# A change to a kernel

A Trainium2 kernel in Tile for eight cores. Each change is traced through the code before it is run; then its result is given, and at the end why.

## The inputs

From the reference program:

~~~python
D_MODEL = 2048
BATCH = 1
SEQ = 256
DEPTH = 2
N_MIXERS = 2
SSD_EXPAND = 2
D_INNER = SSD_EXPAND * D_MODEL
HEAD_DIM = 64
N_HEADS = D_INNER // HEAD_DIM
N_GROUPS = 8
HEADS_PER_GROUP = N_HEADS // N_GROUPS
D_STATE = 128
CONV_WIDTH = 5
CHUNK = 128
D_BC = N_GROUPS * D_STATE
D_XBC = D_INNER + 2 * D_BC
D_IN_PROJ = D_INNER + D_XBC + 2 * N_HEADS
DT_MIN = 1e-3
DT_MAX = 1e-1
A_INIT_MIN = 1.0
A_INIT_MAX = 16.0
POOL_WINDOWS = (2, 4, 8, 16)
N_POOL_GROUPS = len(POOL_WINDOWS)
POOL_GROUP_DIM = D_MODEL // N_POOL_GROUPS
D_FF = 4 * D_MODEL
DEEPNORM_ALPHA = (2.0 * DEPTH) ** 0.25
DEEPNORM_BETA = (8.0 * DEPTH) ** -0.25
LN_EPS = 1e-5
RMS_EPS = 1e-5
N_SSD_LAYERS = (DEPTH + 1) // 2
N_POOL_LAYERS = DEPTH // 2
kernel_name = "bidir_ssd_pool_hybrid_deepnorm"
~~~

The reference program's inputs, by name, type and shape, before any split over the cores:

~~~text
x: bfloat16 [1, 256, 2048]
ssd_in_proj: bfloat16 [1, 2048, 10368]
ssd_conv_w: bfloat16 [1, 5, 1, 6144]
ssd_conv_b: bfloat16 [1, 6144]
ssd_dt_bias: bfloat16 [1, 2, 64]
ssd_A_log: bfloat16 [1, 2, 64]
ssd_D: bfloat16 [1, 64]
ssd_norm_w: bfloat16 [1, 4096]
ssd_out_proj: bfloat16 [1, 4096, 2048]
pool_w: bfloat16 [1, 4, 512, 512]
pool_b: bfloat16 [1, 4, 512]
pool_scale: bfloat16 [1, 2048]
mlp_w1: bfloat16 [2, 2048, 8192]
mlp_w2: bfloat16 [2, 8192, 2048]
ln_mix_g: bfloat16 [2, 2048]
ln_mix_b: bfloat16 [2, 2048]
ln_ffn_g: bfloat16 [2, 2048]
ln_ffn_b: bfloat16 [2, 2048]
~~~

## The kernel

This version passes the check below.

~~~python
import heapq
import numpy as np
import ml_dtypes
import concourse.bass as bass
from concourse import mybir
BF = mybir.dt.bfloat16
F32 = mybir.dt.float32
ALU = mybir.AluOpType
AF = mybir.ActivationFunctionType
ET = mybir.EngineType
ALPHA = 4.0 ** 0.25
GR = [list(range(8))]
EIGHT = ("core_a", "core_b", "hbm")
FOUR = ("core_a", "core_b")
P0 = [0, 104, 192, 256]
P1 = [0, 96, 184, 256]
def input_shard_spec():
    return {
        "ssd_out_proj": (None, EIGHT, None),
        "ssd_norm_w": (None, EIGHT),
        "ssd_D": (None, EIGHT),
        "mlp_w1": (None, None, EIGHT),
        "mlp_w2": (None, EIGHT, None),
        "pool_w": (None, FOUR, "hbm", None),
        "pool_b": (None, FOUR, None),
        "pool_scale": (None, FOUR),
    }
def _tables():
    p = np.arange(128)
    com = np.zeros((128, 148), np.float32)
    for h in range(8):
        com[h, (h % 2) * 64 : (h % 2) * 64 + 64] = 1.0
        com[h, 128 + h // 2] = 1.0
    for j in range(3):
        for dh in range(16):
            com[16 * j + dh, 132 + dh] = 1.0
            com[64 + 16 * j + dh, 132 + dh] = 1.0
    nch = len(P0) - 1
    per = np.zeros((8, 128, 80 + nch * 256), np.float32)
    t = np.arange(256)
    for g in range(8):
        for d in range(2):
            for h in range(8):
                per[g, d * 64 + g * 8 + h, 32 + d * 8 + h] = 1.0
        win = (2, 4, 8, 16)[g // 2]
        lo = np.clip(t - win // 2, 0, 256)
        hi = np.clip(t - win // 2 + win, 0, 256)
        band = np.zeros((256, 256))
        for tt in range(256):
            band[lo[tt] : hi[tt], tt] = 1.0 / (hi[tt] - lo[tt])
            band[tt, tt] -= 1.0
        for c in range(nch):
            n = P0[c + 1] - P0[c]
            per[g, 0:n, 80 + c * 256 : 80 + (c + 1) * 256] = band[P0[c] : P0[c + 1], :]
            per[g, n, 80 + c * 256 + P1[c] : 80 + c * 256 + P1[c + 1]] = 1.0
    return com.astype(ml_dtypes.bfloat16), per.astype(ml_dtypes.bfloat16)
class Stream:
    def __init__(self):
        self.t, self.d, self.q, self.n, self.held = 0.0, 0.0, [], 0, {}
    def spend(self, count, cols):
        self.t += count * max(26.0, cols / 1.95)
        self.poll()
    def work(self, ns, after=250):
        self.d = max(self.d, self.t + after) + ns
    def push(self, gen, at):
        heapq.heappush(self.q, (at, self.n, gen))
        self.n += 1
    def spawn(self, gen):
        self.step(gen)
        return gen
    def step(self, gen):
        try:
            wait = next(gen)
        except StopIteration:
            return
        if isinstance(wait, str):
            self.held[wait] = gen
        else:
            self.push(gen, (max(self.t, self.d) if isinstance(wait, tuple) else self.t) + np.sum(wait))
    def fire(self, name):
        self.step(self.held.pop(name))
    def poll(self):
        while self.q and self.q[0][0] <= self.t:
            self.step(heapq.heappop(self.q)[2])
    def until(self, done):
        while not done():
            at, _, gen = heapq.heappop(self.q)
            while self.t + 220 < at:
                self.idle()
                self.t += 220
            self.t = max(self.t, at)
            self.step(gen)
def kernel(tc, ins, outs):
    nc = tc.nc
    with tc.sbuf_pool(name="sb", bufs=1) as P, tc.psum_pool(name="ps", bufs=7) as PS:
        with tc.manual_schedule(engines={ET.PE, ET.Activation, ET.DVE}):
            _body(tc, nc, ins, outs, P, PS)
def _body(tc, nc, ins, outs, P, PS):
    V, S, G, PE = nc.vector, nc.scalar, nc.gpsimd, nc.tensor
    com_np, per_np = _tables()
    com_d = nc.inline_tensor(com_np, name="com_tab")
    per_d = nc.inline_tensor(per_np, name="per_tab")
    st = Stream()
    early = tc.sbuf_pool(name="early", bufs=1)
    EP = early.__enter__()
    def bank(dt=F32):
        return PS.tile([128, 512 if dt == F32 else 1024], dt, tag="b", name="b")
    tiny = P.tile([128, 1], F32, name="tiny")
    warm = P.tile([128, 128], BF, name="warm")
    V.memset(warm[:], 0.0)
    ones1 = P.tile([128, 256], BF, name="ones1")
    V.memset(ones1[:], 1.0)
    onesln = P.tile([128, 128], BF, name="onesln")
    V.memset(onesln[:], 1.0 / 2048.0)
    ident = P.tile([128, 128], BF, name="ident")
    G.affine_select(
        out=ident[:], in_=ones1[:, 0:128], compare_op=ALU.is_equal, fill=0.0, base=0, pattern=[[1, 128]],
        channel_multiplier=-1,
    )
    masks = P.tile([128, 2, 128], BF, name="masks")
    G.affine_select(
        out=masks[:, 0, :], in_=warm[:, 0:128], compare_op=ALU.is_ge, fill=-1e30, base=0, pattern=[[1, 128]],
        channel_multiplier=-1,
    )
    G.affine_select(
        out=masks[:, 1, :], in_=warm[:, 0:128], compare_op=ALU.is_ge, fill=-1e30, base=0, pattern=[[-1, 128]],
        channel_multiplier=1,
    )
    corner = P.tile([128, 128], BF, name="corner")
    G.affine_select(
        out=corner[:], in_=warm[:], compare_op=ALU.not_equal, fill=0.5, base=-254, pattern=[[1, 128]],
        channel_multiplier=1,
    )
    xin = P.tile([128, 4096], BF, tag="rt", bufs=1, name="xin")[:].rearrange("p (t f) -> p t f", t=2)
    xd = ins["x"][0, :, :].rearrange("(t p) f -> p t f", p=128)
    pid_s = nc.sync.partition_id()
    nc.scalar.dma_start(out=xin[:, :, 0:1024], in_=xd[:, :, 0:1024])
    S.activation(out=tiny[:], in_=ones1[:, 0:1], func=AF.Exp)
    pid_v = nc.vector.partition_id()
    wv = ins["ssd_in_proj"][0, :, :].rearrange("(k p) f -> p k f", p=128)
    def wtile():
        return P.tile([128, 8192], BF, tag="w", bufs=8, name="w")
    wxs = wtile()
    wxs3 = wxs[:].rearrange("p (k f) -> p k f", k=16)
    for hh in range(4):
        nc.sync.dma_start(
            out=wxs3[:, hh * 4 : hh * 4 + 4, :], in_=wv[:, hh * 4 : hh * 4 + 4, bass.ds(pid_s * 512 + 4096, 512)]
        )
        if hh == 0:
            nc.sync.dma_start(out=xin[:, :, 1024:2048], in_=xd[:, :, 1024:2048])
    cw = EP.tile([6, 768], BF, name="cw")
    for src, dst in ((ins["ssd_conv_w"][0, :, 0, :], cw[0:5, :]), (ins["ssd_conv_b"], cw[5:6, :])):
        nc.sync.dma_start(out=dst[:, 0:512], in_=src[:, bass.ds(pid_s * 512, 512)])
        nc.sync.dma_start(out=dst[:, 512:640], in_=src[:, bass.ds(pid_s * 128 + 4096, 128)])
        nc.sync.dma_start(out=dst[:, 640:768], in_=src[:, bass.ds(pid_s * 128 + 5120, 128)])
    wz = wtile()
    wz3 = wz[:].rearrange("p (j k f) -> p j k f", j=2, k=16)
    def wz_load(jj):
        for hh in range(2):
            nc.sync.dma_start(
                out=wz3[:, jj, hh * 8 : hh * 8 + 8, :],
                in_=wv[:, hh * 8 : hh * 8 + 8, bass.ds(pid_s * 512 + jj * 256, 256)],
            )
    pt = P.tile([128, per_np.shape[2]], BF, name="pt")
    com = P.tile([128, 148], BF, name="com")
    G.dma_start(out=com[:], in_=com_d[:, :])
    pr = EP.tile([16, 128], BF, name="pr")
    G.memset(pr[:], 0.0)
    G.dma_start(out=pr[0:1, :], in_=ins["ssd_dt_bias"][:, :, :].rearrange("a d h -> a (d h)"))
    G.dma_start(out=pr[1:2, :], in_=ins["ssd_A_log"][:, :, :].rearrange("a d h -> a (d h)"))
    G.dma_start(out=pr[2:6, :], in_=ins["ssd_norm_w"][0, :].rearrange("(j c) -> j c", c=128))
    G.dma_start(out=pr[6:7, 0:8], in_=ins["ssd_D"][:, :])
    psr = P.tile([128, 512], BF, name="psr")
    G.dma_start(out=psr[0:127, :], in_=ins["pool_scale"][0:1, :].to_broadcast([127, 512]))
    G.dma_start(out=psr[127:128, :], in_=ins["pool_b"][0, 0, :].rearrange("(a f) -> a f", a=1))
    e2, j4, m16 = com[:, 0:128], com[:, 128:132], com[:, 132:148]
    selw = pt[:, 0:80]
    band = pt[:, 80:].rearrange("p (c f) -> p c f", f=256)
    lnr = EP.tile([128, 128], BF, name="lnr")
    for a, nm in enumerate(("ln_mix_g", "ln_mix_b", "ln_ffn_g", "ln_ffn_b")):
        G.dma_start(out=lnr[a * 32 : a * 32 + 32, :], in_=ins[nm][:, :].rearrange("i (k p) -> (i k) p", p=128))
    wsm = wtile()
    wdt = wsm[:, 0:2048].rearrange("p (k f) -> p k f", k=16)
    wbc = wsm[:, 2048:6144].rearrange("p (k n f) -> p k n f", k=16, n=2)
    nc.sync.dma_start(out=wdt, in_=wv[:, :, 10240:10368])
    wz_load(0)
    nc.sync.dma_start(out=wbc[:, :, 0, :], in_=wv[:, :, bass.ds(pid_s * 128 + 8192, 128)])
    nc.sync.dma_start(out=wbc[:, :, 1, :], in_=wv[:, :, bass.ds(pid_s * 128 + 9216, 128)])
    nc.sync.dma_start(out=pt[:], in_=per_d[bass.ds(pid_s, 1), :, :].rearrange("a p f -> (a p) f"))
    wz_load(1)
    wo = wtile()
    wo3 = wo[:].rearrange("p (j f) -> p j f", j=4)
    wod = ins["ssd_out_proj"][0, :, :].rearrange("(j p) f -> p j f", p=128)
    for hh in range(4):
        nc.sync.dma_start(out=wo3[:, hh, :], in_=wod[:, hh, :])
    W1, W2, paced = [], [], []
    def load(w3, wd, big):
        nk, nf = w3.shape[1], w3.shape[2]
        rows, cols = (4096 // nf, nf) if big else (2 if nf < 1024 else 1, min(nf, 1024))
        for o in range(0, nk, rows):
            for f in range(0, nf, cols):
                one = nc.sync.dma_start(out=w3[:, o : o + rows, f : f + cols], in_=wd[:, o : o + rows, f : f + cols])
                if len(paced) >= 5:
                    tc.add_manual_dep(
                        one.ins, paced[-(2 if len(paced) < 32 else 3)].ins.name,
                        mybir.DependencyInfo(mybir.DependencyClass.Sync, mybir.DependencyReason.DATA),
                        reason="paced weights",
                    )
                paced.append(one)
    pw = P.tile([128, 2, 512], BF, name="pw")
    for i in range(2):
        for lst, nm, nk in ((W1, "mlp_w1", 8), (W2, "mlp_w2", 4)):
            wd = ins[nm][i, :, :].rearrange("(k p) f -> p k f", p=128)
            tiles = []
            for o in range(2):
                w3 = wtile()[:].rearrange("p (k f) -> p k f", k=nk)
                load(w3, wd[:, o * nk : (o + 1) * nk, :], (i, nk) == (0, 8))
                tiles.append(w3)
            lst.append(tiles)
        if i == 0:
            load(pw[:], ins["pool_w"][0, 0, :, :].rearrange("(k p) f -> p k f", p=128), False)
    identf = P.tile([128, 128], F32, name="identf")
    G.tensor_copy(identf[:], ident[:])
    nhalf = P.tile([128, 2], F32, name="nhalf")
    G.memset(nhalf[:], -0.5)
    fs = EP.tile([112, 256], BF, name="fs")
    G.memset(fs[:], 1.0)
    lc = P.tile([112, 256], BF, name="lc")
    G.memset(lc[:], 1.0)
    xp = EP.tile([128, 6, 260], BF, name="xp")
    G.memset(xp[:, :, 0:2], 0.0)
    G.memset(xp[:, :, 258:260], 0.0)
    m16f = EP.tile([112, 16], F32, name="m16f")
    V.tensor_copy(m16f[:], m16[0:112, :])
    mm16 = EP.tile([112, 16, 128], BF, name="mm16")
    for dh in range(16):
        G.tensor_scalar(
            out=mm16[:, dh, :], in0=ones1[0:112, 0:128], scalar1=m16f[:, dh : dh + 1], scalar2=None, op0=ALU.mult
        )
    wb = PS.tile([128, 512], F32, tag="idle", bufs=1, name="wb")
    def idle():
        PE.matmul(
            wb[:].rearrange("p (a f) -> p a f", a=4), lhsT=warm[:], rhs=warm[:].unsqueeze(1).to_broadcast([128, 4, 128]),
            start=True, stop=True,
        )
    st.idle = idle
    for _ in range(9):
        idle()
    xT = P.tile([128, 16, 256], BF, name="xT")
    for hh in range(2):
        for t in range(2):
            b = bank(BF)
            for k in range(8):
                o = hh * 1024 + k * 128
                PE.transpose(b[:, k * 128 : (k + 1) * 128], xin[:, t, o : o + 128], ident[:])
            dst = xT[:, hh * 8 : hh * 8 + 8, t * 128 : (t + 1) * 128]
            (V.tensor_copy if t == 0 else S.copy)(dst, b[:].rearrange("p (k f) -> p k f", k=8))
    act = P.tile([128, 6, 256], BF, name="act")
    xsb = [bank() for _ in range(4)]
    def xs_mm(k0, k1):
        for k in range(k0, k1):
            for j in range(4):
                PE.matmul(
                    xsb[j][:, 0:256], lhsT=wxs3[:, k, j * 128 : (j + 1) * 128], rhs=xT[:, k, :],
                    start=k == 0, stop=k == 15,
                )
    xs_mm(0, 16)
    for j in range(4):
        (S.copy if j % 2 == 0 else V.tensor_copy)(xp[:, j, 2:258], xsb[j][:, 0:256])
    zs = P.tile([128, 4, 256], BF, name="zs")
    zw = P.tile([128, 4, 256], BF, name="zw")
    def z_mm(j, c0, c1):
        b = bank()
        cs, n = slice(c0 * 128, c1 * 128), (c1 - c0) * 128
        for k in range(16):
            PE.matmul(
                b[:, 0:n], lhsT=wz3[:, j // 2, k, (j % 2) * 128 : (j % 2) * 128 + 128], rhs=xT[:, k, cs],
                start=k == 0, stop=k == 15,
            )
        st.spend(16, n)
        th = P.tile([128, 256], BF, tag="zth", bufs=2, name="zth")
        S.activation(out=th[:, 0:n], in_=b[:, 0:n], func=AF.Tanh, scale=0.5)
        V.scalar_tensor_tensor(out=zs[:, j, cs], in0=th[:, 0:n], scalar=1.0, in1=b[:, 0:n], op0=ALU.add, op1=ALU.mult)
        V.tensor_scalar(out=zw[:, j, cs], in0=zs[:, j, cs], scalar1=normw[:, j : j + 1], scalar2=None, op0=ALU.mult)
    pc = bank(BF)
    for j in range(6):
        PE.transpose(pc[:, j * 8 : j * 8 + 6], cw[0:6, j * 128 : (j + 1) * 128], ident[0:6, 0:6])
    PE.transpose(pc[:, 64:80], pr[0:16, :], ident[0:16, 0:16])
    pcol = P.tile([128, 80], F32, name="pcol")
    V.tensor_copy(
        pcol[:, 0:48].rearrange("p (j k) -> p j k", k=8)[:, :, 0:6],
        pc[:, 0:48].rearrange("p (j k) -> p j k", k=8)[:, :, 0:6],
    )
    V.tensor_copy(pcol[:, 64:80], pc[:, 64:80])
    dtb, alog, normw, dcol = pcol[:, 64:65], pcol[:, 65:66], pcol[:, 66:70], pcol[:, 70:71]
    nega = P.tile([128, 1], F32, name="nega")
    S.activation(out=nega[:], in_=alog, func=AF.Exp)
    V.tensor_scalar(out=nega[:], in0=nega[:], scalar1=-1.0, scalar2=None, op0=ALU.mult)
    dm = EP.tile([8, 4], BF, name="dm")
    V.tensor_scalar(out=dm[:], in0=j4[0:8, :], scalar1=dcol[0:8, :], scalar2=None, op0=ALU.mult)
    diag = EP.tile([128, 6, 6, 128], BF, name="diag")
    ddiag = P.tile([128, 4, 128], BF, name="ddiag")
    def dbuild(j):
        for k in range(6):
            (V if j < 4 else G).tensor_scalar(
                out=diag[:, j, k, :], in0=ident[:], scalar1=pcol[:, j * 8 + k : j * 8 + k + 1], scalar2=0.5,
                op0=ALU.mult, op1=ALU.mult,
            )
    dbuild(4)
    dbuild(5)
    dps = bank()
    for k in range(16):
        PE.matmul(dps[:, 0:256], lhsT=wdt[:, k, :], rhs=xT[:, k, :], start=k == 0, stop=k == 15)
    def f32t(name):
        return EP.tile([128, 256], F32, name=name)
    ab, dt = f32t("ab"), f32t("dt")
    S.activation(out=ab[:], in_=dps[:, 0:256], func=AF.Abs, bias=dtb)
    V.tensor_scalar(out=dt[:], in0=dps[:, 0:256], scalar1=dtb, scalar2=0.0, op0=ALU.add, op1=ALU.max)
    S.activation(out=ab[:], in_=ab[:], func=AF.Exp, scale=-1.0)
    dbuild(0)
    dbuild(1)
    S.activation(out=ab[:], in_=ab[:], func=AF.Ln, bias=1.0)
    V.tensor_tensor(out=dt[:], in0=dt[:], in1=ab[:], op=ALU.add)
    da, fc, lnd = f32t("da"), f32t("fc"), f32t("lnd")
    V.tensor_scalar(out=lnd[:], in0=dt[:], scalar1=1e-38, scalar2=None, op0=ALU.max)
    S.activation(out=lnd[:], in_=lnd[:], func=AF.Ln)
    V.tensor_scalar(out=da[:], in0=dt[:], scalar1=nega[:], scalar2=None, op0=ALU.mult)
    V.tensor_tensor_scan(out=fc[:], data0=ones1[:], data1=da[:], initial=0.0, op0=ALU.mult, op1=ALU.add)
    tot = EP.tile([128, 1], F32, name="tot")
    V.tensor_copy(tot[64:128, :], fc[64:128, 255:256])
    V.tensor_tensor(out=fc[64:128, :], in0=da[64:128, :], in1=fc[64:128, :], op=ALU.subtract)
    V.tensor_scalar(out=fc[64:128, :], in0=fc[64:128, :], scalar1=tot[64:128, :], scalar2=None, op0=ALU.add)
    V.tensor_tensor(out=lnd[:], in0=lnd[:], in1=fc[:], op=ALU.subtract)
    splits = []
    for E, src in ((V, fc), (G, lnd)):
        his = []
        for j in range(3):
            h = EP.tile([128, 256], BF, tag="split", bufs=6, name="split")
            E.tensor_copy(h[:], src[:])
            if j < 2:
                E.tensor_tensor(out=src[:], in0=src[:], in1=h[:], op=ALU.subtract)
            his.append(h)
        splits.append(his)
    z_mm(0, 0, 2)
    z_mm(1, 0, 2)
    dpd = bank()
    PE.matmul(dpd[:, 0:4], lhsT=e2[0:8, :], rhs=dm[:], start=True, stop=True)
    dexp = P.tile([128, 4], F32, name="dexp")
    V.tensor_copy(dexp[:], dpd[:, 0:4])
    for j in range(4):
        G.tensor_scalar(out=ddiag[:, j, :], in0=ident[:], scalar1=dexp[:, j : j + 1], scalar2=None, op0=ALU.mult)
    def conv(js):
        cb = bank()
        for n, j in enumerate(js):
            o = cb[:, n * 256 : (n + 1) * 256]
            PE.matmul(o, lhsT=diag[:, j, 5, :], rhs=ones1[:], start=True, stop=False)
            for k in range(5):
                PE.matmul(o, lhsT=diag[:, j, k, :], rhs=xp[:, j, k : k + 256], start=False, stop=k == 4)
        th = EP.tile([128, 512], BF, tag="th", bufs=2, name="th")
        S.activation(out=th[:], in_=cb[:], func=AF.Tanh)
        V.scalar_tensor_tensor(
            out=act[:, js[0] : js[0] + 2, :].rearrange("p n f -> p (n f)"), in0=th[:], scalar=1.0, in1=cb[:],
            op0=ALU.add, op1=ALU.mult,
        )
    bb = bank()
    def bc_mm(n):
        o = bb[:, n * 256 : (n + 1) * 256]
        for k in range(16):
            PE.matmul(o, lhsT=wbc[:, k, n, :], rhs=xT[:, k, :], start=k == 0, stop=k == 15)
        S.copy(xp[:, 4 + n, 2:258], o)
    bc_mm(0)
    dbuild(2)
    dbuild(3)
    conv((0, 1))
    bc_mm(1)
    fps = bank()
    for j in range(3):
        o = 32 - 16 * j
        PE.matmul(fps[0:48, 0:256], lhsT=selw[:, o : o + 48], rhs=splits[0][j][:], start=j == 0, stop=j == 2)
    V.tensor_copy(fs[0:48, :], fps[0:48, 0:256])
    rt = P.tile([128, 4096], BF, tag="rt", bufs=1, name="rt")[0:112, :].rearrange("p (d f) -> p d f", d=16)
    def rbuild(c):
        cs = slice(c * 128, (c + 1) * 128)
        V.tensor_tensor(
            out=rt[:, :, cs], in0=fs[:, cs].unsqueeze(1).to_broadcast([112, 16, 128]), in1=mm16[:], op=ALU.mult
        )
    rbuild(0)
    conv((2, 3))
    for j in range(3):
        o = 32 - 16 * j
        PE.matmul(fps[64:112, 256:512], lhsT=selw[:, o : o + 48], rhs=splits[1][j][:], start=j == 0, stop=j == 2)
    S.copy(lc[64:112, :], fps[64:112, 256:512])
    conv((4, 5))
    xr = P.tile([128, 2, 512], BF, name="xr")
    xps = bank(BF)
    for s in range(2):
        for j in range(4):
            PE.transpose(xps[:, s * 512 + j * 128 : s * 512 + (j + 1) * 128], act[:, j, s * 128 : (s + 1) * 128], ident[:])
    V.tensor_copy(xr[:].rearrange("p s f -> p (s f)"), xps[:])
    gs = P.tile([128, 2, 256], BF, name="gs")
    def scores():
        gps = bank()
        for s in range(2):
            PE.matmul(
                gps[:, s * 256 : (s + 1) * 256], lhsT=act[:, 4, s * 128 : (s + 1) * 128], rhs=act[:, 5, :],
                start=True, stop=True,
            )
        S.copy(gs[:].rearrange("p s f -> p (s f)"), gps[:])
    lnp = bank(BF)
    PE.transpose(lnp[:, 0:128], lnr[:], ident[:])
    lnc = P.tile([128, 4, 2, 16], F32, name="lnc")
    V.tensor_copy(lnc[:].rearrange("p a i k -> p (a i k)"), lnp[:, 0:128])
    def decay(d, s, c, hg):
        b = bank()
        v = b[:].rearrange("p (h m) -> p h m", h=4)
        dh = d * 8 + hg * 4
        PE.matmul(
            v, lhsT=lc[:, s * 128 : (s + 1) * 128], rhs=rt[:, dh : dh + 4, c * 128 : (c + 1) * 128],
            start=True, stop=s != c,
        )
        if s == c:
            PE.matmul(
                v, lhsT=ident[:], rhs=masks[:, d : d + 1, :].to_broadcast([128, 4, 128]), start=False, stop=True
            )
        e = P.tile([128, 4, 128], BF, tag="e", bufs=8, name="e")
        S.activation(out=e[:].rearrange("p h m -> p (h m)"), in_=b[:], func=AF.Exp)
        return e
    def gmul(e, s, c):
        V.tensor_tensor(
            out=e[:], in0=e[:], in1=gs[:, s : s + 1, c * 128 : (c + 1) * 128].to_broadcast([128, 4, 128]), op=ALU.mult
        )
    def decays(c, between=None):
        wd, wf, es = [], [], []
        for hg in range(2):
            es.append((decay(0, c, c, hg), decay(1, c, c, hg), decay(c ^ 1, c ^ 1, c, hg)))
            if hg == 0 and between:
                between()
        for ef, eb, eo in es:
            V.tensor_tensor(out=ef[:], in0=ef[:], in1=eb[:], op=ALU.add)
            gmul(ef, c, c)
            gmul(eo, c ^ 1, c)
            wd.append(ef)
            wf.append(eo)
        st.spend(10, 512)
        return wd, wf
    gy = P.tile([128, 4, 256], BF, name="gy")
    rs = P.tile([128, 256], F32, name="rs")
    rdone = []
    def y_mm(c, ws):
        wd, wf = ws
        b = bank()
        cs = slice(c * 128, (c + 1) * 128)
        for j in range(4):
            PE.matmul(
                b[:, j * 128 : (j + 1) * 128], lhsT=ddiag[:, j, :], rhs=act[:, j, cs], start=True, stop=False,
                skip_group_check=True,
            )
            for hh in range(2):
                h = 2 * j + hh
                o = b[hh * 64 : hh * 64 + 64, j * 128 : (j + 1) * 128]
                PE.matmul(
                    o, lhsT=xr[:, c, h * 64 : (h + 1) * 64], rhs=wd[h // 4][:, h % 4, :], start=False, stop=False,
                    skip_group_check=True,
                )
                PE.matmul(
                    o, lhsT=xr[:, c ^ 1, h * 64 : (h + 1) * 64], rhs=wf[h // 4][:, h % 4, :], start=False, stop=True,
                    skip_group_check=True,
                )
        st.spend(20, 128)
        b4 = b[:].rearrange("p (j f) -> p j f", j=4)
        yd = P.tile([128, 4, 128], BF, tag="yt", bufs=2, name="yd")
        if c == 1:
            V.tensor_tensor(out=gy[:, :, cs], in0=b4, in1=zw[:, :, cs], op=ALU.mult)
        V.tensor_tensor(out=yd[:], in0=b4, in1=zs[:, :, cs], op=ALU.mult)
        if c == 0:
            V.tensor_tensor(out=gy[:, :, cs], in0=b4, in1=zw[:, :, cs], op=ALU.mult)
        sq = P.tile([128, 4, 128], BF, tag="yt", bufs=2, name="sq")
        S.activation(out=sq[:], in_=yd[:], func=AF.Square)
        return sq
    def rms(c, sq):
        yield 1500
        b = bank()
        for j in range(4):
            PE.matmul(b[:, 0:1], lhsT=sq[:, j, :], rhs=ones1[:, 0:1], start=j == 0, stop=j == 3)
        ms = P.tile([128, 1], F32, tag="ms", bufs=2, name="ms")
        V.tensor_scalar(out=ms[:], in0=b[:, 0:1], scalar1=1.0 / 512, scalar2=4e-5, op0=ALU.mult, op1=ALU.add)
        G.tensor_tensor(out=ms[:], in0=ms[:], in1=nhalf[:, 0:1], op=ALU.pow)
        yield 1500
        b = bank()
        PE.matmul(b[:, 0:128], lhsT=ms[:].to_broadcast([128, 128]), rhs=identf[:], start=True, stop=True)
        S.copy(rs[:, c * 128 : (c + 1) * 128], b[:, 0:128])
        rdone.append(c)
    turn = [0]
    def exchange(*pairs, **kw):
        turn[0] += 1
        with tc.collective(
            replica_groups=GR, shared_outs=[d for d, _ in pairs], sems=len(pairs), stream=f"s{turn[0] % 4}"
        ) as cc:
            for (dst, src), sem in zip(pairs, cc.sems):
                inc = cc.remote_dma_broadcast_einops(dst, src, remote_sem=sem, **kw)
                cc.wait_inc(sem, inc, acquire=[dst])
    A2A = dict(rearrange="R p S f -> S p R f")
    def newpart(tk):
        return LP.tile([128, 2, 8, 8, tk], BF, tag="part", bufs=2, name="part")
    def quarter(part, d4):
        return part[:, d4 // 2, :, d4 % 2 * 4 : d4 % 2 * 4 + 4, :].rearrange("p s d t -> p d s t")
    def scatter(part, tk):
        recv = LP.tile([128, 2, 8, 8 * tk], BF, tag="recv", bufs=2, name="recv")
        exchange(*((recv[:, h], part[:, h].rearrange("p s d t -> p s (d t)")) for h in range(2)), **A2A)
        return recv
    def reduce8(recv, tk, onto=None):
        b = onto or bank()
        F = 16 * tk
        for r in range(8):
            PE.matmul(
                b[:, 0:F].rearrange("p (h f) -> p h f", h=2), lhsT=ident[:], rhs=recv[:, :, r, :],
                start=r == 0 and not onto, stop=r == 7,
            )
        st.spend(8, F)
        return b
    def bc_t(ap, tk):
        return ap.unsqueeze(1).to_broadcast([128, 16, tk])
    def bc_d(ap, tk):
        return ap.unsqueeze(2).to_broadcast([128, 16, tk])
    def norm(b, res, tk, a, i, own):
        F = 16 * tk
        u = LP.tile([128, 16, tk], F32, tag="u", bufs=2, name="u")
        shp = dict(k=2) if len(res.shape) == 4 else None
        uo = u[:].rearrange("p (r k) t -> p r k t", k=2) if shp else u[:]
        bi = b[:, 0:F].rearrange("p (r k t) -> p r k t", k=2, t=tk) if shp else b[:, 0:F].rearrange("p (d t) -> p d t", t=tk)
        V.scalar_tensor_tensor(out=uo, in0=res, scalar=ALPHA, in1=bi, op0=ALU.mult, op1=ALU.add)
        us = LP.tile([128, 2, 16, tk], BF, tag="us", bufs=2, name="us")
        V.tensor_tensor(out=us[:, 1, :, :], in0=u[:], in1=u[:], op=ALU.mult)
        V.tensor_copy(us[:, 0, :, :], u[:])
        st.work(850)
        yield (250,)
        sp = bank()
        for d in range(16):
            PE.matmul(sp[:, 0 : 2 * tk], lhsT=onesln[:], rhs=us[:, :, d, :], start=d == 0, stop=d == 15)
        st.spend(16, 2 * tk)
        yield 200
        vr = LP.tile([128, tk], F32, tag="vr", bufs=2, name="vr")
        V.tensor_copy(vr[:], sp[:, 0:tk])
        V.tensor_tensor(out=u[:], in0=u[:], in1=bc_t(vr[:], tk), op=ALU.subtract)
        V.tensor_tensor(out=vr[:], in0=vr[:], in1=vr[:], op=ALU.mult)
        V.tensor_tensor(out=vr[:], in0=sp[:, tk : 2 * tk], in1=vr[:], op=ALU.subtract)
        V.tensor_scalar(out=vr[:], in0=vr[:], scalar1=0.0, scalar2=1e-5, op0=ALU.max, op1=ALU.add)
        V.tensor_tensor(out=u[:], in0=u[:], in1=bc_d(lnc[:, a, i, :], tk), op=ALU.mult)
        st.work(1150, 0)
        yield (-350,)
        S.activation(out=vr[:], in_=vr[:], func=AF.Sqrt)
        st.work(1000, 0)
        V.reciprocal(vr[:], vr[:])
        V.tensor_tensor(out=u[:], in0=u[:], in1=bc_t(vr[:], tk), op=ALU.mult)
        V.tensor_tensor(out=own[:], in0=u[:], in1=bc_d(lnc[:, a + 1, i, :], tk), op=ALU.add)
    def norm_fast(b, tk, a, i, own):
        F = 16 * tk
        bv = b[:, 0:F].rearrange("p (d t) -> p d t", t=tk)
        us = LP.tile([128, 2, 16, tk], BF, tag="us", bufs=2, name="us")
        u = LP.tile([128, 16, tk], F32, tag="u", bufs=2, name="u")
        V.tensor_copy(us[:, 0], bv)
        S.activation(out=us[:, 1], in_=bv, func=AF.Square)
        yield 400
        sp = bank()
        for d in range(16):
            PE.matmul(sp[:, 0 : 2 * tk], lhsT=onesln[:], rhs=us[:, :, d, :], start=d == 0, stop=d == 15)
        vr = LP.tile([128, tk], F32, tag="vr", bufs=2, name="vr")
        mv = LP.tile([128, tk], F32, tag="mv", bufs=1, name="mv")
        S.activation(out=vr[:], in_=sp[:, 0:tk], func=AF.Square)
        V.tensor_copy(mv[:], sp[:, 0:tk])
        V.tensor_tensor(out=u[:], in0=bv, in1=bc_t(mv[:], tk), op=ALU.subtract)
        V.tensor_tensor(out=vr[:], in0=sp[:, tk : 2 * tk], in1=vr[:], op=ALU.subtract)
        V.tensor_scalar(out=vr[:], in0=vr[:], scalar1=0.0, scalar2=1e-5, op0=ALU.max, op1=ALU.add)
        S.activation(out=vr[:], in_=vr[:], func=AF.Sqrt)
        V.tensor_tensor(out=u[:], in0=u[:], in1=bc_d(lnc[:, a, i, :], tk), op=ALU.mult)
        V.reciprocal(vr[:], vr[:])
        for h in range(2):
            V.tensor_tensor(
                out=u[:, h * 8 : h * 8 + 8], in0=u[:, h * 8 : h * 8 + 8],
                in1=vr[:].unsqueeze(1).to_broadcast([128, 8, tk]), op=ALU.mult,
            )
        for h in range(2):
            V.tensor_tensor(
                out=own[:, h * 8 : h * 8 + 8], in0=u[:, h * 8 : h * 8 + 8],
                in1=lnc[:, a + 1, i, h * 8 : h * 8 + 8].unsqueeze(2).to_broadcast([128, 8, tk]), op=ALU.add,
            )
        yield 2000
    def newown(tk):
        return LP.tile([128, 16, tk], BF, tag="own", bufs=4, name="own")
    def gather(own, tk):
        every = LP.tile([128, 8, 16, tk], BF, tag="every", bufs=2, name="every")
        exchange((every[:], own[:]), repeat="R p d t -> S p R d t")
        return every
    RSW, AGW = 3000, 2300
    np_ = len(P0) - 1
    ev = {}
    own1 = {}
    def chain_mix0(i, part, a, tk):
        recv = scatter(part, tk)
        yield "first" if i == 0 else RSW + 2400
        b = reduce8(recv, tk)
        own = newown(tk)
        yield from norm(b, xT[:, :, bass.ds(pid_v * tk + a, tk)], tk, 0, 0, own)
        own1[0, i] = own
        e = gather(own, tk)
        yield (AGW,)
        ev[0, i] = e
    def mlp(L, i, n, tk):
        every = ev[L, i]
        hT = LP.tile([128, 8, n], BF, tag="hT", bufs=2, name="hT")
        for mm in range(2):
            b = bank()
            for m in range(4):
                mf = (mm * 4 + m) * 128
                for k in range(16):
                    PE.matmul(
                        b[:, m * n : (m + 1) * n], lhsT=W1[L][k // 8][:, k % 8, mf : mf + 128],
                        rhs=every[:, :, k, :], start=k == 0, stop=k == 15,
                    )
                    if k % 4 == 3:
                        st.spend(4, n)
            r = LP.tile([128, 4 * n], BF, tag="r", bufs=2, name="r")
            S.activation(out=r[:], in_=b[:, 0 : 4 * n], func=AF.Relu)
            S.activation(out=hT[:, mm * 4 : mm * 4 + 4, :].rearrange("p m f -> p (m f)"), in_=r[:], func=AF.Square)
        part = newpart(tk)
        bs = [None] * 4
        def half(d4, m0, m1, q, first):
            d = d4 * 4 + q
            for m in range(m0, m1):
                PE.matmul(
                    bs[d4][:, q * n : (q + 1) * n], lhsT=W2[L][m // 4][:, m % 4, d * 128 : (d + 1) * 128],
                    rhs=hT[:, m, :], start=m == 0 and first, stop=m == 7, skip_group_check=True,
                )
            st.spend(m1 - m0, n)
        def evac(d4):
            S.copy(
                quarter(part, d4),
                bs[d4][:, 0 : 4 * n].rearrange("p (d s t) -> p d s t", d=4, s=8),
            )
        for d4 in range(2):
            bs[d4] = bank()
            for q in range(4):
                half(d4, 0, 4, q, q == 0)
        for d4 in range(2):
            for q in range(4):
                half(d4, 4, 8, q, False)
            evac(d4)
        for d4 in range(2, 4):
            bs[d4] = bank()
            for q in range(4):
                half(d4, 0, 4, q, True)
                half(d4, 4, 8, q, False)
            evac(d4)
        return part
    def out_proj(a, n, tk):
        part = newpart(tk)
        c = (a + n - 1) // 128
        todo = []
        def flush():
            for d4, b in todo:
                V.tensor_tensor(
                    out=quarter(part, d4),
                    in0=b[:, 0 : 4 * n].rearrange("p (d s t) -> p d s t", d=4, s=8),
                    in1=rs[:, a : a + n].rearrange("p (s t) -> p s t", s=8).unsqueeze(1).to_broadcast([128, 4, 8, tk]),
                    op=ALU.mult,
                )
            todo.clear()
        for d4 in range(4):
            b = bank()
            for q in range(4):
                d = d4 * 4 + q
                for j in range(4):
                    PE.matmul(
                        b[:, q * n : (q + 1) * n], lhsT=wo3[:, j, d * 128 : (d + 1) * 128], rhs=gy[:, j, a : a + n],
                        start=j == 0, stop=j == 3,
                    )
                st.spend(4, n)
            todo.append((d4, b))
            if c in rdone:
                flush()
        st.until(lambda: c in rdone)
        flush()
        return part
    def span(B, i):
        return B[i], B[i + 1] - B[i], (B[i + 1] - B[i]) // 8
    ws = decays(0, scores)
    z_mm(2, 0, 1)
    z_mm(3, 0, 1)
    st.spawn(rms(0, y_mm(0, ws)))
    z_mm(2, 1, 2)
    rbuild(1)
    z_mm(3, 1, 2)
    early.__exit__(None, None, None)
    late = tc.sbuf_pool(name="late", bufs=1, reuse_waits="tile")
    LP = late.__enter__()
    a, n, tk = span(P0, 0)
    assert n <= 128
    part = out_proj(a, n, tk)
    st.spawn(chain_mix0(0, part, a, tk))
    ws = decays(1)
    st.fire("first")
    S.activation(out=tiny[:], in_=ones1[:, 0:1], func=AF.Sqrt)
    sq = y_mm(1, ws)
    st.spawn(rms(1, sq))
    for i in range(1, np_):
        a, n, tk = span(P0, i)
        part = out_proj(a, n, tk)
        st.spawn(chain_mix0(i, part, a, tk))
    blk = P.tile([128, 4096], BF, tag="rt", bufs=1, name="blk")
    xc = blk[:, 0:512].rearrange("p (k f) -> p k f", k=2)
    qb = {}
    def chain_pool(i, part, a, tk):
        n = 8 * tk
        recv = scatter(part, tk)
        yield RSW
        b = reduce8(recv, tk)
        own = newown(tk)
        yield from norm(b, own1[0, i][:], tk, 2, 0, own)
        rc = LP.tile([128, 8, 2, tk], BF, tag="recv", bufs=2, name="rc")
        exchange((rc[:].rearrange("p r k t -> p r (k t)"), own[:].rearrange("p (s k) t -> p s (k t)", k=2)), **A2A)
        yield (1900,)
        st.work(350, 0)
        V.tensor_copy(xc[:, :, a : a + n].rearrange("p k (r t) -> p r k t", r=8), rc[:])
        yield (100,)
        b = bank()
        PE.matmul(b[0 : n + 1, :], lhsT=corner[:, 127 - n : 128], rhs=psr[:], start=True, stop=False, skip_group_check=True)
        for k in range(2):
            PE.matmul(
                b[0:n, :], lhsT=xc[:, k, a : a + n], rhs=pw[:, k, :], start=False, stop=k == 1, skip_group_check=True
            )
        st.spend(3, 512)
        q = blk[:, 512 + 512 * i : 1024 + 512 * i]
        qb[i] = q
        V.tensor_tensor(out=q[0 : n + 1, :], in0=b[0 : n + 1, :], in1=psr[0 : n + 1, :], op=ALU.mult)
        st.work(650)
        b0, n1, tk1 = span(P1, i)
        p2 = LP.tile([128, 8, 6, tk1], BF, tag="part", bufs=2, name="p2")
        V.tensor_copy(p2[:, :, 4:6, :], xc[:, :, b0 : b0 + n1].rearrange("p k (s t) -> p s k t", s=8))
        yield (100,)
        b = bank()
        chs = [c for c in (i - 1, i) if c >= 0]
        for o in range(4):
            for c in chs:
                nc_ = P0[c + 1] - P0[c] + (c == i)
                PE.matmul(
                    b[:, o * n1 : (o + 1) * n1], lhsT=qb[c][0:nc_, o * 128 : (o + 1) * 128],
                    rhs=band[0:nc_, c, b0 : b0 + n1], start=c == chs[0], stop=c == chs[-1],
                )
        st.spend(4 * len(chs), n1)
        S.copy(
            p2[:, :, 0:4, :].rearrange("p s o t -> p o s t"), b[:, 0 : 4 * n1].rearrange("p (o s t) -> p o s t", o=4, s=8)
        )
        r2 = LP.tile([128, 8, 6, tk1], BF, tag="recv", bufs=2, name="r2")
        exchange((r2[:].rearrange("p r k t -> p r (k t)"), p2[:].rearrange("p s k t -> p s (k t)")), **A2A)
        yield 2900
        b = bank()
        F = 16 * tk1
        rv = r2[:].rearrange("p (g h) k t -> p g h k t", h=2)
        for h in range(2):
            PE.matmul(
                b[:, 0:F].rearrange("p (g o t) -> p g o t", g=4, o=4), lhsT=ident[:], rhs=rv[:, :, h, 0:4, :],
                start=h == 0, stop=h == 1,
            )
        st.spend(2, F)
        own = newown(tk1)
        yield from norm(b, r2[:, :, 4:6, :], tk1, 0, 1, own)
        own1[1, i] = own
        e = gather(own, tk1)
        yield (AGW,)
        ev[1, i] = e
    for i in range(np_):
        a, n, tk = span(P0, i)
        st.until(lambda: (0, i) in ev)
        part = mlp(0, i, n, tk)
        st.spawn(chain_pool(i, part, a, tk))
    left = [np_]
    adiag = masks
    alo = ALPHA - float(ml_dtypes.bfloat16(ALPHA))
    V.tensor_scalar(out=adiag[:, 0, :], in0=ident[:], scalar1=ALPHA, scalar2=None, op0=ALU.mult)
    V.tensor_scalar(out=adiag[:, 1, :], in0=ident[:], scalar1=alo, scalar2=None, op0=ALU.mult)
    def own2t(w, h2, tk):
        ot = LP.tile([16, 1024], BF, tag="recv", bufs=2, name="ot")
        return ot[0:tk, :], w[0:tk, :].rearrange("p (r f) -> p r f", r=8)
    def chain_out(i, part, a, tk):
        n = 8 * tk
        recv = scatter(part, tk)
        own = newown(tk)
        if i == np_ - 1:
            ares = bank()
            for h in range(2):
                PE.matmul(
                    ares[:, 0 : 16 * tk], lhsT=adiag[:, h, :], rhs=own1[1, i][:].rearrange("p d t -> p (d t)"),
                    start=h == 0, stop=False,
                )
            yield 1500
            yield from norm_fast(reduce8(recv, tk, ares), tk, 2, 1, own)
        else:
            yield RSW
            yield from norm(reduce8(recv, tk), own1[1, i][:], tk, 2, 1, own)
            yield (200,)
        prs = []
        for h2 in range(2):
            w = wtile()
            ot, ob = own2t(w, h2, tk)
            for hh in range(2):
                b = bank(BF)
                for q in range(4):
                    PE.transpose(b[0:tk, q * 128 : (q + 1) * 128], own[:, h2 * 8 + hh * 4 + q, :], ident[:])
                (S.copy if hh % 2 == 0 else V.tensor_copy)(ot[:, hh * 512 : (hh + 1) * 512], b[0:tk, 0:512])
            st.spend(8, 128)
            prs.append((ob, ot))
        exchange(*prs, repeat="R p f -> S p R f")
        for h2 in range(2):
            nc.sync.dma_start(
                out=outs[0][0, a : a + n, h2 * 1024 : (h2 + 1) * 1024].rearrange("(r t) f -> t r f", t=tk),
                in_=prs[h2][0],
            )
        left[0] -= 1
    for i in range(np_):
        a, n, tk = span(P1, i)
        st.until(lambda: (1, i) in ev)
        part = mlp(1, i, n, tk)
        st.spawn(chain_out(i, part, a, tk))
    st.until(lambda: left[0] == 0)
    late.__exit__(None, None, None)
~~~

## The check

Each version is built for the chip and then run in the instruction-level simulator with its race detector on. The run must end, and the outputs must be finite and agree with the reference within bounds. A version can fail by a data race, a semaphore race, a deadlock, NaN or inf, wrong values, a read of memory that it has not written, or a refusal by the build. The simulator fills memory that was never written with NaN and refuses most reads of bytes that still belong to an earlier tile. Tile gives a tile its slot at its first write; tiles of one tag take their slots in the order in which the code first writes them, while other ready work may be reordered; a deadlock over slots is found when the kernel is built.

## Change 1, to the kernel above

~~~diff
--- before.py
+++ after.py
@@ -277,7 +277,8 @@
                 b[:, 0:n], lhsT=wz3[:, j // 2, k, (j % 2) * 128 : (j % 2) * 128 + 128], rhs=xT[:, k, cs],
                 start=k == 0, stop=k == 15,
             )
-        st.spend(16, n)
+            if k % 4 == 3:
+                st.spend(4, n)
         th = P.tile([128, 256], BF, tag="zth", bufs=2, name="zth")
         S.activation(out=th[:, 0:n], in_=b[:, 0:n], func=AF.Tanh, scale=0.5)
         V.scalar_tensor_tensor(out=zs[:, j, cs], in0=th[:, 0:n], scalar=1.0, in1=b[:, 0:n], op0=ALU.add, op1=ALU.mult)
@@ -416,14 +417,19 @@
         dh = d * 8 + hg * 4
         PE.matmul(
             v, lhsT=lc[:, s * 128 : (s + 1) * 128], rhs=rt[:, dh : dh + 4, c * 128 : (c + 1) * 128],
-            start=True, stop=s != c,
+            start=True, stop=s != c or hg == 0,
         )
-        if s == c:
+        if s == c and hg:
             PE.matmul(
                 v, lhsT=ident[:], rhs=masks[:, d : d + 1, :].to_broadcast([128, 4, 128]), start=False, stop=True
             )
         e = P.tile([128, 4, 128], BF, tag="e", bufs=8, name="e")
         S.activation(out=e[:].rearrange("p h m -> p (h m)"), in_=b[:], func=AF.Exp)
+        if s == c and not hg:
+            G.affine_select(
+                out=e[:], in_=e[:], compare_op=ALU.is_ge, fill=0.0, base=0, pattern=[[0, 4], [1 - 2 * d, 128]],
+                channel_multiplier=2 * d - 1,
+            )
         return e
     def gmul(e, s, c):
         V.tensor_tensor(
@@ -452,18 +458,14 @@
         cs = slice(c * 128, (c + 1) * 128)
         for j in range(4):
             PE.matmul(
-                b[:, j * 128 : (j + 1) * 128], lhsT=ddiag[:, j, :], rhs=act[:, j, cs], start=True, stop=False,
+                b[:, j * 128 : (j + 1) * 128], lhsT=ddiag[:, j, :], rhs=act[:, j, cs], start=j == 0, stop=False,
                 skip_group_check=True,
             )
-            for hh in range(2):
-                h = 2 * j + hh
-                o = b[hh * 64 : hh * 64 + 64, j * 128 : (j + 1) * 128]
+        for h in (0, 2, 1, 3, 5, 7, 4, 6):
+            o = b[h % 2 * 64 : h % 2 * 64 + 64, h // 2 * 128 : h // 2 * 128 + 128]
+            for x, w in ((c, wd), (c ^ 1, wf)):
                 PE.matmul(
-                    o, lhsT=xr[:, c, h * 64 : (h + 1) * 64], rhs=wd[h // 4][:, h % 4, :], start=False, stop=False,
-                    skip_group_check=True,
-                )
-                PE.matmul(
-                    o, lhsT=xr[:, c ^ 1, h * 64 : (h + 1) * 64], rhs=wf[h // 4][:, h % 4, :], start=False, stop=True,
+                    o, lhsT=xr[:, x, h * 64 : (h + 1) * 64], rhs=w[h // 4][:, h % 4, :], start=False, stop=x != c,
                     skip_group_check=True,
                 )
         st.spend(20, 128)
@@ -478,7 +480,7 @@
         S.activation(out=sq[:], in_=yd[:], func=AF.Square)
         return sq
     def rms(c, sq):
-        yield 1500
+        yield 1250
         b = bank()
         for j in range(4):
             PE.matmul(b[:, 0:1], lhsT=sq[:, j, :], rhs=ones1[:, 0:1], start=j == 0, stop=j == 3)
@@ -688,8 +690,8 @@
     z_mm(3, 0, 1)
     st.spawn(rms(0, y_mm(0, ws)))
     z_mm(2, 1, 2)
+    z_mm(3, 1, 2)
     rbuild(1)
-    z_mm(3, 1, 2)
     early.__exit__(None, None, None)
     late = tc.sbuf_pool(name="late", bufs=1, reuse_waits="tile")
     LP = late.__enter__()
~~~

### Trace

1. The hunks, in order.
 - `z_mm`: `st.spend(16, n)` becomes `st.spend(4, n)` four times inside the k loop. It touches the host-side clock `st` and the moment at which queued generators issue.
 - `decay`: for `hg == 0` the mask matmul goes. The first matmul gets `stop=True`, and `G.affine_select` runs on `e` (SBUF, bf16, tag "e", 8 slots) after the Exp.
 - `y_mm`: `start` only at j == 0. The eight heads are visited in the order 0,2,1,3,5,7,4,6, after all four ddiag matmuls, in one PSUM bank.
 - `rms`: first yield 1250 instead of 1500.
 - Main body: `rbuild(1)` moves behind `z_mm(3, 1, 2)`; it touches `rt`, `fs`, `mm16`.

2. `z_mm` with polls inside. In `z_mm(0)` and `z_mm(1)` nothing is queued, so the polls do nothing. `z_mm(2,0,1)` and `z_mm(3,0,1)` run before `rms(0)` is spawned, so again nothing is queued. `z_mm(2,1,2)` adds 4·max(26, 128/1.95 = 65.6) = 262 ns per poll and 1050 per call, 2100 for two calls. `rms(0)` becomes due at 1250, so its first part issues inside `z_mm(3,1,2)`, after k = 3 (1312 ns). Can that damage the open accumulation? `rms` takes its own `bank()`. The `z_mm` tile was first written at k = 0, so it keeps its slot, and the `start=True` in `rms` clears bits of another bank only. The Trainium skill's PSUM page limits a zero region to the 2 KiB bank of the output.

3. Could a slot be missing in that nesting? Tag "b" has 7 banks. At that point `z_mm`'s bank and the `rms` bank are live; earlier ones, including that of `y_mm`, have their readers already issued on V and S. `rms` reads `sq`, written by S earlier, and `ms` goes V, then G. The second yield of 1500 puts the next part past 2800, which falls in `out_proj` or its `until`. There `rdone` is tested, and `st.until(lambda: c in rdone)` closes the read of `rs`.

4. `rbuild(1)` moved. It reads `fs` and `mm16` from the early pool and still stands before `early.__exit__`. It writes `rt[:, :, 128:256]`, which only `decays(1)` reads, later. `decays(0)` reads columns 0:128 (c = 0, also for s = 1). No reader is overtaken.

5. `y_mm`, written bits. Column groups of 128 fp32 in one 512-column bank. j = 0 with `start=True` writes 128 partitions, so bits of the whole bank clear in all quadrants; columns 0:128 are then set. j = 1, 2, 3 without start meet clear bits in 128:512, overwrite, and set them. Does a head matmul meet a clear bit? h = 0: partitions 0:64, columns 0:128, set by j = 0. h = 5: partitions 64:128, columns 256:384, set by j = 2. h = 6: partitions 0:64, columns 384:512, set by j = 3. All add. The second start that formerly cleared bits is gone, and no later start hits this bank until `yd` and `gy` read it.

6. Head operands. In the new loop `x, w` runs over `(c, wd), (c ^ 1, wf)`. h = 5: `w[1][:, 1, :]`, `xr[:, x, 320:384]`, output at `5 % 2 * 64` = 64, columns `5 // 2 * 128` = 256. This matches the old `j = 2, hh = 1`. `stop=x != c` is True only at the second matmul of each head. All eight heads appear once.

7. `decay`, the select's direction. Old mask for d = 0: pattern `[[1,128]]`, multiplier -1, keeps t - s >= 0. New: `1 - 2*0 = 1`, `2*0 - 1 = -1`, the same. d = 1: -1 and +1, keeping s - t >= 0, as in `masks[:, 1, :]`. The 4-head dimension has step 0, so each head gets the same triangle. Both operands are SBUF, so the rule that GpSimd cannot reach PSUM is kept. The tile is [128, 4, 128] with the matching pattern counts.

8. Ordering of the select. S writes `e`, G rewrites it in place, then V adds `ef` and `eb` in `decays`. Tile tracks the accesses of `e`, and the add is written later, so V waits for G. Does G wait on V in a ring? The select needs only the Exp on S, which needs a PE matmul on `lc` and `rt`, all written earlier. `decays(0)` takes 6 of the 8 "e" slots; the third tile of `decays(1)` needs a slot that one of these six tiles frees, and their last readers are in `decays(0)` and `y_mm(0)`, already issued. No cycle shows.

9. Values between Exp and select. `fs` holds three splits of `fc` selected per head in `rt`; `lc` holds ones and the splits of `lnd - fc`. The bank holds fc[t] - fc[s] + ln dt[s]. For d = 0, `fc` is a running sum of `dt * (-A)` and falls with t. In the kept half the difference is at most 0. In the other half, t < s, it is the positive sum of dt·A over up to 127 steps. Formerly -1e30 was added before the Exp, giving 0. For `hg == 0` nothing is added now.

10. How large is that sum? `A_INIT_MAX = 16.0` and `DT_MAX = 1e-1` allow 127·1.6 = 203. Exp overflows fp32, and bf16 with its like range, above about 88.7. With ln dt near -2.3 the exponent must pass roughly 91, so a mean dt·A above 0.72 suffices; A = 14 with dt = 0.06 does it. The `hg == 0` heads number 4 per direction and core: 64 pairs over eight cores. If, as the constants suggest, dt is log-uniform in 1e-3..1e-1 and A uniform in 1..16, about one pair in twenty passes, before the projected part of dt raises the mean. The drawing itself is not printed, but several such heads are likely. Then `S.activation(... func=AF.Exp)` writes +inf into corners of `e`.

11. Does the inf reach an output? The select replaces the whole forbidden triangle by `fill=0.0`, and a select does not multiply, so 0·inf does not arise. `gmul` and the matmuls see finite numbers. The off-diagonal tile `decay(c ^ 1, c ^ 1, c)` has s != c with direction 1 for c = 0 and direction 0 for c = 1, both with nonpositive differences, so it stays finite. The final values would agree. The inf exists in SBUF between S and G, and G reads it. Whether the simulator stops at a non-finite intermediate is not printed; the failure list names "NaN or inf" apart from the requirement on outputs.

12. Weighing. Polls, PSUM bits, head order, the moved `rbuild(1)` and the select's geometry all close. One place stays open: Exp on unmasked exponents for `hg == 0`, where the -1e30 was the guard against overflow. Overflow is likely with these ranges, and the select removes it only after it has been written. The forecast is that the run meets an inf on the way at that Exp; the remaining chance is that intermediates are not checked or the drawn dt·A stay smaller, in which case the outputs would be right.

Verdict before the run: it produces NaN or inf (chance of passing: 43 in 100).

### Result

The version produced NaN or inf.

~~~text
concourse.bass_interp.WorkerFailure: Worker process crashed during simulation: 1 (exit code 1), 2 (exit code 1), 3 (exit code 1), 5 (exit code 1), 6 (exit code 1), 7 (exit code 1)
Worker 1 raised bass_rust.NonfiniteError: dt.float32@b_668_set:[[512, 128], [1, 512]]_acted has 51 nonfinite elements, 0.07781982421875%
(The other workers' errors are in this exception's `raised`, and on stderr.)
~~~

## Trying a fix

Step 10 found it: without the mask matmul for `hg == 0`, Exp overflows. Worker 1's `b_668` is a bank-shaped `[[512, 128], [1, 512]]` operand; 51 of its 65,536 `_acted` elements are 0.0778 %. Six workers crashed. Step 11's later select cannot help; the exponent needs a bound before Exp.

~~~diff
--- before.py
+++ after.py
@@ -425,6 +425,11 @@
             )
         e = P.tile([128, 4, 128], BF, tag="e", bufs=8, name="e")
-        S.activation(out=e[:].rearrange("p h m -> p (h m)"), in_=b[:], func=AF.Exp)
-        if s == c and not hg:
+        bounded = s == c and hg == 0
+        if bounded:
+            V.tensor_scalar(out=b[:], in0=b[:], scalar1=-1.0, scalar2=-60.0, op0=ALU.mult, op1=ALU.max)
+        S.activation(
+            out=e[:].rearrange("p h m -> p (h m)"), in_=b[:], func=AF.Exp, scale=-1.0 if bounded else 1.0
+        )
+        if bounded:
             G.affine_select(
                 out=e[:], in_=e[:], compare_op=ALU.is_ge, fill=0.0, base=0, pattern=[[0, 4], [1 - 2 * d, 128]],
~~~

The bank then holds max(-x, -60), and Exp with scale -1.0 gives exp(min(x, 60)), about 1.1e26 at most, finite in bf16. Kept exponents are at most ln dt, far below 60, so they are unchanged; the select zeroes the rest. No slot is added. New is one V step between PE and S on the same bank, which Tile orders. A fault hidden behind the first remains the main risk. Chance of passing: 88 in 100.

The patched version passed the check.

The run confirms that bounding the exponent before Exp removes the nonfinite activation result and that nothing behind it fails the check; it was not run on a chip. The patch removes the inf that the check objects to and keeps the change whole, the select included. It gives up only the direct step from PE to S: the four `hg == 0` diagonal banks now wait for one V pass.

## Why change 1 failed

The rule that decides the case, that a nonfinite activation result stops the run even where a later select overwrites it, comes from the message. The message names no instruction; that it is the Exp in `decay` rests on the patch, which touches only that function and passes. Before the change the mask matmul put every forbidden exponent near -1e30, so Exp gave 0.

On a chip this inf would be overwritten unused, so only the checker objects.

The trace in hindsight. The forecast was right. Steps 9 and 10 decided it. Their numbers recount: 127·1.6 is 203.2, 91/127 is 0.72, and 4 heads, 2 directions and 8 cores give 64 pairs. The "one pair in twenty" rests on an assumed drawing of dt and A that is not printed.

Step 5 undercounts in "The second start that formerly cleared bits": j = 1, 2 and 3 each had `start=True`, so three later starts went. Its conclusion stands, and the patched version, which keeps the new `y_mm`, passed.

The first result settles the doubt in steps 11 and 12 whether a nonfinite intermediate stops the run: it does. It also shows that the drawn values overflow on at least worker 1; the other five listed workers' errors are not printed. Step 11's "The final values would agree" was not run for the unpatched exponents; with the exponent bounded at 60 and the same select, the outputs agreed within bounds.

To carry over. When a mask added before an Exp is replaced by a select on its result, make sure that the exponent over the discarded elements cannot overflow, and bound it where it can: an overflow there stops this check even though the select discards it.
